# A change to a kernel

A Trainium2 kernel in raw Bass. Each change is traced through the code before it is run; then its result is given, and at the end why.

## The inputs

From the reference program:

~~~python
D_MODEL = 2048
BATCH = 1
SEQ = 256
DEPTH = 1
HEAD_DIM = 128
N_SB_HEADS = 8
N_NSA_HEADS = 8
N_NSA_KV = 2
NSA_GROUP = N_NSA_HEADS // N_NSA_KV
SB_WIDTH = N_SB_HEADS * HEAD_DIM
NSA_WIDTH = N_NSA_HEADS * HEAD_DIM
KV_WIDTH = N_NSA_KV * HEAD_DIM
MIX_WIDTH = SB_WIDTH + NSA_WIDTH
N_GATES = 3 * N_NSA_HEADS
IN_SPLITS = (SB_WIDTH, SB_WIDTH, SB_WIDTH, NSA_WIDTH, KV_WIDTH, KV_WIDTH, KV_WIDTH, KV_WIDTH, KV_WIDTH, KV_WIDTH, N_GATES)
IN_COLS = sum(IN_SPLITS)
Q_BLOCK = 128
CMP_BLOCK = 32
CMP_STRIDE = 16
CMP_HIDDEN = 256
SEL_BLOCK = 64
N_SELECT = 16
SEL_Q_CHUNK = 32
WINDOW = 512
N_BUCKETS = 32
MAX_DISTANCE = 128
PEER_HEADS = 8
PEER_N_KEYS = 128
PEER_N_EXPERTS = PEER_N_KEYS * PEER_N_KEYS
PEER_D_KEY = 256
PEER_TOPK = 16
PEER_TOKEN_CHUNK = 128
EPS = 1e-6
NEG = -1e30
BIG = 1e30
kernel_name = 'hybrid_sb_nsa_peer_layer'
_drawn_inputs = setup_inputs
def setup_inputs(seed: int = 0) -> dict:
    key = jax.random.key(seed)
    ks = jax.random.split(key, 19)
    f32 = jnp.float32
    L = DEPTH
    def nrm(k, shape, scale):
        return jax.random.normal(k, shape, f32) * scale
    def gain(k, shape):
        return 1.0 + 0.02 * jax.random.normal(k, shape, f32)
    return {
        'x': nrm(ks[0], (BATCH, SEQ, D_MODEL), 1.0),
        'norm1_g': gain(ks[1], (L, D_MODEL)),
        'w_in': nrm(ks[2], (L, D_MODEL, IN_COLS), D_MODEL ** -0.5),
        'cmp_pe': nrm(ks[3], (L, CMP_BLOCK, HEAD_DIM), 0.2),
        'cmp_k_w1': nrm(ks[4], (L, CMP_BLOCK * HEAD_DIM, CMP_HIDDEN), (CMP_BLOCK * HEAD_DIM) ** -0.5),
        'cmp_k_w2': nrm(ks[5], (L, CMP_HIDDEN, HEAD_DIM), CMP_HIDDEN ** -0.5),
        'cmp_v_w1': nrm(ks[6], (L, CMP_BLOCK * HEAD_DIM, CMP_HIDDEN), (CMP_BLOCK * HEAD_DIM) ** -0.5),
        'cmp_v_w2': nrm(ks[7], (L, CMP_HIDDEN, HEAD_DIM), CMP_HIDDEN ** -0.5),
        'q_norm_g': gain(ks[8], (L, HEAD_DIM)),
        'k_norm_g': gain(ks[9], (L, HEAD_DIM)),
        'rel_bias_table': nrm(ks[10], (N_BUCKETS, N_NSA_HEADS), 0.5),
        'sb_out_g': gain(ks[11], (L, SB_WIDTH)),
        'nsa_out_g': gain(ks[12], (L, NSA_WIDTH)),
        'w_out': nrm(ks[13], (L, MIX_WIDTH, D_MODEL), MIX_WIDTH ** -0.5),
        'norm2_g': gain(ks[14], (L, D_MODEL)),
        'peer_w_query': nrm(ks[15], (L, D_MODEL, PEER_HEADS * PEER_D_KEY), D_MODEL ** -0.5),
        'peer_sub_keys': nrm(ks[16], (L, PEER_HEADS, 2, PEER_N_KEYS, PEER_D_KEY // 2), (PEER_D_KEY // 2) ** -0.5),
        'peer_expert_u': nrm(ks[17], (L, PEER_N_EXPERTS, D_MODEL), D_MODEL ** -0.5),
        'peer_expert_v': nrm(ks[18], (L, PEER_N_EXPERTS, D_MODEL), 0.5),
    }
def setup_inputs(seed=0):
    import zlib
    import numpy as np
    out = dict(_drawn_inputs(seed))
    spreads = {}
    factors = {'q_norm_g': 3.388,
     'k_norm_g': 3.317,
     'sb_out_g': 28.928,
     'nsa_out_g': 29.453,
     'norm2_g': 16.037}
    for name, (base, spread) in spreads.items():
        noise = np.random.default_rng([zlib.crc32(name.encode()), seed]).standard_normal(out[name].shape)
        drawn = base * np.exp(spread * noise) if base else spread * noise
        out[name] = jnp.asarray(drawn.astype(out[name].dtype))
    for name, factor in factors.items():
        out[name] = (out[name] * factor).astype(out[name].dtype)
    return out
~~~

## The kernel

This version passes the check below. Parts that the changes do not touch are left out, as marked.

~~~python
from contextlib import ExitStack
import numpy as np
import concourse.bass as bass
from concourse import mybir
ALU = mybir.AluOpType
ACT = mybir.ActivationFunctionType
F32 = mybir.dt.float32
F32R = mybir.dt.float32r
U32 = mybir.dt.uint32
AX_X = mybir.AxisListType.X
P = 128
T = 256
D = 2048
TT = T // P
KC = D // P
HD = 128
NH = 8
NG = 2
GROUP = NH // NG
IN_COLS = 5656
EPS = 1e-6
NEG = -1e30
SCALE = HD ** -0.5
CMP_BLOCK, CMP_STRIDE, CMP_HIDDEN = 32, 16, 256
NC = (T - CMP_BLOCK) // CMP_STRIDE + 1
N_BUCKETS, MAX_DISTANCE = 32, 128
NKEYS = 128
TOPK = 16
HP = 2 * NH
NE = NKEYS * NKEYS
COL_QSB, COL_KSB, COL_VSB, COL_Q = 0, 1024, 2048, 3072
COL_KCMP, COL_VCMP, COL_KSLC, COL_VSLC, COL_KWIN, COL_VWIN, COL_GATE = 4096, 4352, 4608, 4864, 5120, 5376, 5632
N_GATES = IN_COLS - COL_GATE
G_NORM1, G_NORM2, G_MIX, G_Q, G_K, G_PE = 0, 16, 32, 48, 49, 50
G_ALL = G_PE + CMP_BLOCK
RAW = 4
SPLIT = 2
STEP = 1024
CHUNK = 512
W_IN_CHUNKS = COL_GATE // CHUNK
STEPS_PER_CHUNK = D * CHUNK // P // STEP
TAIL_STEPS = 2
TAIL_K = KC // TAIL_STEPS
W_CHUNKS = D // CHUNK
CMP_STEPS = 2 * CMP_BLOCK * HD * CMP_HIDDEN // P // STEP
CMP_L = STEP // CMP_HIDDEN
RAW_IN = 0
RAW_CMP = RAW_IN + W_IN_CHUNKS * STEPS_PER_CHUNK
RAW_OUT = RAW_CMP + CMP_STEPS
RAW_QUERY = RAW_OUT + W_CHUNKS * STEPS_PER_CHUNK
SP_IN = 0
SP_TAIL = SP_IN + W_IN_CHUNKS * STEPS_PER_CHUNK
SP_OUT = SP_TAIL + TAIL_STEPS
SP_QUERY = SP_OUT + W_CHUNKS * STEPS_PER_CHUNK
CH_IN, CH_TAIL, CH_OUT = 0, W_IN_CHUNKS, W_IN_CHUNKS + 1
CH_QUERY = CH_OUT + W_CHUNKS
BIAS_W = 512
BESIDE = 3
BESIDE_STEPS = BESIDE * STEPS_PER_CHUNK
FIRST_BESIDE = W_IN_CHUNKS - BESIDE
ROUNDS = 2 * NH // 2
BIG = 128 * T
HEADS = TT * NH
HEAD_OPS = 26
PICKS = HEADS * TOPK
RING = 6
LAG = 20
STEPS = PICKS + LAG
V_PE = 1024
DIAGS = 4
def u_place(m):
    return m + max(0, m - LAG)
def v_place(m):
    return m + min(PICKS, m + LAG + 1)
def v_before(g):
    return sum(v_place(m) < g for m in range(PICKS))
def bucket_onehot():
    dist = np.maximum(T - np.arange(BIAS_W), 0)
    exact = N_BUCKETS // 2
    ratio = np.log(np.maximum(dist, 1).astype(np.float32) / np.float32(exact)) / np.float32(np.log(MAX_DISTANCE / exact))
    large = np.minimum(exact + (ratio * (N_BUCKETS - exact)).astype(np.int32), N_BUCKETS - 1)
    bucket = np.where(dist < exact, dist, large)
    return (np.arange(N_BUCKETS)[:, None] == bucket[None, :]).astype(np.float32)
def layer(nc, x, norm1_g, w_in, cmp_pe, cmp_k_w1, cmp_k_w2, cmp_v_w1, cmp_v_w2, q_norm_g, k_norm_g,
          rel_bias_table, sb_out_g, nsa_out_g, w_out, norm2_g, peer_w_query, peer_sub_keys,
          peer_expert_u, peer_expert_v, onehot, out):
    with ExitStack() as ctx:
        def sb(name, shape, dt=F32):
            return ctx.enter_context(nc.sbuf_tensor(name, shape, dt))
        sems = {}
        def sem(name):
            if name not in sems:
                sems[name] = ctx.enter_context(nc.semaphore(name))
            return sems[name]
        bias_dram = nc.dram_tensor("bias_dram", [NH, P, BIAS_W + 1], F32, kind="Internal").ap()
        big = sb("big", [P, BIG])
        raw = sb("raw", [P, RAW, STEP])
        split_hi = sb("split_hi", [P, SPLIT, STEP], F32R)
        split_lo = sb("split_lo", [P, SPLIT, STEP], F32R)
# ... lines 100 to 111 left out
        ps = ctx.enter_context(nc.psum_tensor("ps", [P, 8, 512], F32))
        psf = ps[:, :, :].rearrange("p b n -> p (b n)")
        at = [0]
        def tiny(n):
            at[0] += n
            assert at[0] <= 320
            return small[:, at[0] - n:at[0]]
# ... lines 119 to 136 left out
        def part(n, at=None):
            a = at_big[0] if at is None else at
            at_big[0] = a + n
            assert a + n <= BIG
            return big[:, a:a + n]
        X = part(TT * D).rearrange("p (t d) -> p t d", t=TT)
        A_PROJ = TT * D
        PROJ = part(TT * IN_COLS).rearrange("p (t n) -> p t n", t=TT)
        MIX = part(TT * D).rearrange("p (t d) -> p t d", t=TT)
        A_XN = A_PROJ + TT * IN_COLS + TT * D
        XN = part(TT * D).rearrange("p (t d) -> p t d", t=TT)
        QKT = part(4 * 512, A_XN).rearrange("p (h n) -> p h n", h=4)
# ... lines 149 to 154 left out
        BIAS = part(NH * 384).rearrange("p (h n) -> p h n", h=NH)
        A_QT = at_big[0]
        QT = part(NH * T).rearrange("p (h n) -> p h n", h=NH)
        KT = part(2 * NG * T).rearrange("p (b g n) -> p b g n", b=2, g=NG)
        KVC = part(2 * NG * T).rearrange("p (b g n) -> p b g n", b=2, g=NG)
        W2S = part(512).rearrange("p (w n) -> p w n", w=4)
        neg_tri, neg_ones, before = part(P), part(P), part(P)
        cmp_p = KVC.rearrange("p b g n -> p (b g n)")[:, 0:16 * NC]
        SQ = big[:, A_QT:A_QT + 2048]
        SQK = big[:, A_QT + 2048:A_QT + 3072]
        gain_rows = MIX[:, 0, 1536:1536 + P]
        HG = big[:, A_XN:A_XN + 512].rearrange("p (v n) -> p v n", v=2)
        HGT = big[:, A_XN + 512:A_XN + 768].rearrange("p (w n) -> p w n", w=4)
        KCV = big[:, A_XN + 768:A_XN + 1280].rearrange("p (v g n) -> p v g n", v=2, g=NG)
        KCT = big[:, A_XN + 1280:A_XN + 1312].rearrange("p (g n) -> p g n", g=NG)
        KSQ = big[:, A_XN + 1312:A_XN + 1568].rearrange("p (g n) -> p g n", g=NG)
        GATES_T = big[0:N_GATES, A_XN + 1312:A_XN + 1568]
        BLK = PROJ[:, :, 0:CMP_BLOCK * 64].rearrange("p v (l n) -> p v l n", l=CMP_BLOCK)
        PCT = PROJ[:, 0, 0:2048].rearrange("p (b n) -> p b n", b=16)
        W_TAIL = MIX[:, 1, BIAS_W:BIAS_W + KC * N_GATES].rearrange("p (k n) -> p k n", k=KC)
        tail_raw = MIX[:, 1, BIAS_W:BIAS_W + KC * N_GATES]
        ROWB = MIX[0:NH, 0, 0:BIAS_W]
        TABLE = MIX[0:N_BUCKETS, 0, 1024:1024 + NH]
        ONEHOT = MIX[0:N_BUCKETS, 1, 0:BIAS_W]
        Q = part(TT * CHUNK, A_PROJ).rearrange("p (t n) -> p t n", t=TT)
        PQT = part(4 * T).rearrange("p (w n) -> p w n", w=4)
        SK = part(2048).rearrange("p (w n) -> p w n", w=HP)
        SKT = part(2048).rearrange("p (w n) -> p w n", w=HP)
        A_S = at_big[0]
        S = part(4096).rearrange("p (t w n) -> p t w n", t=TT, w=HP)
# ... lines 185 to 206 left out
        hi_done, split_done, split_free = sem("hi_done"), sem("split_done"), sem("split_free")
# ... lines 208 to 212 left out
        def row_here(eng, g):
            eng.wait_ge(gathered[g % RING], 16 * (g // RING + 1))
            return ring[g % RING]
        def turned_at(use, k):
            return (2 * KC // 4 + k % 4) * T if use == 1 and k < KC // 2 else k * T
        def loaded(eng, slot, g):
            eng.wait_ge(raw_loaded[slot], 16 * (g // RAW + 1))
        block = ctx.enter_context(nc.Block())
        @block.sync
        def _(sp):
            def load(slot, src, shape=None):
                dst = raw[:, slot, :]
                if shape:
                    dst = dst[:, 0:shape[0] * shape[1]].rearrange("p (a b) -> p a b", a=shape[0])
                sp.dma_start(dst, src).then_inc(raw_loaded[slot], 16)
            def chunk(src_k, c, signal, first):
                for s in range(STEPS_PER_CHUNK):
                    if first is not None or s >= RAW:
                        sp.wait_ge(signal, (0 if first is None else first) + s - (RAW if first is None else 0) + 1)
                    load(s % RAW, src_k[:, 2 * s:2 * s + 2, bass.ds(c * CHUNK, CHUNK)], (2, CHUNK))
            for t in range(TT):
                sp.dma_start(X[:, t, :], x_rows[:, t, :]).then_inc(sem(f"x_loaded{t}"), 16)
# ... lines 235 to 241 left out
            for v, w2 in enumerate((cmp_k_w2, cmp_v_w2)):
                sp.dma_start(W2S[:, 2 * v:2 * v + 2, :], w2[0].rearrange("(f p) n -> p f n", p=P)).then_inc(sem("w2_loaded"), 16)
            chunk(win_k, 0, split_done, None)
            with sp.Fori(1, W_IN_CHUNKS) as c:
                chunk(win_k, c, split_done, c * STEPS_PER_CHUNK - RAW)
            for s in range(CMP_STEPS):
                if s < RAW:
                    sp.wait_ge(split_done, SP_TAIL - RAW + s + 1)
                else:
                    sp.wait_ge(cmp_used, s - RAW + 1)
# ... lines 252 to 254 left out
            for s in range(RAW):
                sp.wait_ge(cmp_used, CMP_STEPS - RAW + s + 1)
                load(s, wout_k[:, 2 * s:2 * s + 2, 0:CHUNK], (2, CHUNK))
            for s in range(RAW, STEPS_PER_CHUNK):
                sp.wait_ge(split_done, SP_OUT + s - RAW + 1)
                load(s % RAW, wout_k[:, 2 * s:2 * s + 2, 0:CHUNK], (2, CHUNK))
            sp.wait_ge(sem("nsa_out"), 1)
            sp.dma_start(SK, peer_sub_keys[0].rearrange("h s n d -> n (h s) d")).then_inc(sem("keys_loaded"), 16)
            sp.dma_start(gain_row2, norm2_g.broadcast_to([P, D])).then_inc(sem("gain_row_loaded"), 16)
            with sp.Fori(1, W_CHUNKS) as c:
                chunk(wout_k, c, split_done, c * STEPS_PER_CHUNK + SP_OUT - RAW)
            with sp.Fori(0, W_CHUNKS) as c:
                chunk(wq_k, c, split_done, c * STEPS_PER_CHUNK + SP_QUERY - RAW)
            sp.wait_ge(sem("out_ready"), 1)
            sp.wait_ge(added, PICKS // 2)
# ... lines 270 to 276 left out
        def _(pool):
            made = sem("constants")
            pool.memset(ident[:], 0.0).then_inc(made, 1)
            pool.memset(neg_tri, -1.0).then_inc(made, 1)
            pool.memset(before, 1.0).then_inc(made, 1)
            pool.memset(neg_ones, -1.0).then_inc(made, 1)
            pool.memset(has_block, 1.0).then_inc(made, 1)
            pool.iota(iota[:], pattern=[[1, P]], base=0, channel_multiplier=0, allow_small_or_imprecise_dtypes=True).then_inc(made, 1)
            pool.memset(minus_half, -0.5).then_inc(made, 1)
            pool.wait_ge(made, 7)
            pool.affine_select(out=ident[:], in_=ident[:], compare_op=ALU.not_equal, fill=1.0, base=0,
                               pattern=[[-1, P]], channel_multiplier=1).then_inc(made, 1)
            pool.affine_select(out=neg_tri, in_=neg_tri, compare_op=ALU.is_ge, fill=0.0, base=0,
                               pattern=[[-1, P]], channel_multiplier=1).then_inc(made, 1)
            pool.affine_select(out=before, in_=before, compare_op=ALU.is_gt, fill=0.0, base=0,
                               pattern=[[1, P]], channel_multiplier=-1).then_inc(made, 1)
            pool.affine_select(out=has_block, in_=has_block, compare_op=ALU.is_ge, fill=0.0, base=1 - CMP_BLOCK,
                               pattern=[[0, 1]], channel_multiplier=1).then_inc(made, 1)
            def power(n, v):
                pool.wait_ge(sem("mean_square"), n)
                pool.tensor_tensor(v, v, minus_half[0:v.shape[0], 0:v.shape[1]], ALU.pow).then_inc(sem("inverse_rms"), 1)
            power(1, rstd[:, 0:TT])
            pool.wait_ge(sem("rows_turned"), 1)
            pool.memset(MIX[:, :, 1024:2048], 0.0).then_inc(sem("nsa_cleared"), 1)
            pool.wait_ge(sem("bias_rows"), 1)
            pool.dma_start(bias_dram[:, :, 0:BIAS_W], ROWB.unsqueeze(1).broadcast_to([NH, P, BIAS_W])).then_inc(sem("bias_stored"), 16)
            pool.wait_ge(sem("bias_stored"), 16)
            pool.dma_start(BIAS, bass.AP(tensor=bias_dram.tensor, offset=P, ap=[[BIAS_W, P], [P * (BIAS_W + 1), NH], [1, 384]])).then_inc(sem("bias_loaded"), 16)
            power(2, nrstd[:, 0:TT * NH])
            pool.wait_ge(sem("sb_turned"), 2)
            for v in range(2):
                pool.memset(PROJ[:, v, 0:CMP_BLOCK * 64], 0.0).then_inc(sem("blocks_cleared"), 1)
            power(3, nrstd[:, TT * NH:24])
            power(4, rstd[:, 0:TT])
            power(5, krstd[0:NC])
            power(6, rstd[:, TT:2 * TT])
            power(7, rstd[:, 0:TT])
            def ring_free(g):
                n = g - RING + 1
                if n - v_before(n) > 0:
                    pool.wait_ge(dotted, n - v_before(n))
                if v_before(n) > 0:
                    pool.wait_ge(added, v_before(n))
                    pool.wait_ge(pe_added, v_before(n))
            for m in range(STEPS):
                if m < PICKS:
                    g = u_place(m)
                    if m % TOPK == 0:
                        pool.wait_ge(head_step, (m // TOPK + 1) * HEAD_OPS)
                    ring_free(g)
                    pool.indirect_dma_start(ring[g % RING], None, u_table,
                                            bass.IndirectOffsetOnAxis(pick_row[:, m:m + 1], 0)).then_inc(gathered[g % RING], 16)
                if m >= LAG:
                    g = v_place(m - LAG)
                    ring_free(g)
                    pool.indirect_dma_start(ring[g % RING], None, v_table,
                                            bass.IndirectOffsetOnAxis(pick_row[:, m - LAG:m - LAG + 1], 0)).then_inc(gathered[g % RING], 16)
        @block.scalar
        def _(act):
            act_step = sem("act_step")
            steps = [0]
            def link(ins):
                steps[0] += 1
                ins.then_inc(act_step, 1)
                act.wait_ge(act_step, steps[0])
            def loaded_at(slot, uses):
                act.wait_ge(raw_loaded[slot], 16 * uses)
            def hi_steps(uses0, n0, a, b):
                for s in range(a, b):
                    loaded_at(s % RAW, uses0 + (s // RAW + 1))
                    act.wait_ge(split_free, n0 + s + 1)
                    act.activation(split_hi[:, s % SPLIT, :], raw[:, s % RAW, :], ACT.Copy).then_inc(hi_done, 1)
            def hi_product(raw0, n0, chunks):
                with act.Fori(0, chunks) as c:
                    hi_steps(c * 2 + raw0 // RAW, c * STEPS_PER_CHUNK + n0, SPLIT, STEPS_PER_CHUNK + SPLIT)
            def turned_hi(use, gain0, k0=0, k1=KC):
                for k in range(k0, k1):
                    if k % 2 == 0:
                        act.wait_ge(sem("rows_turned"), (KC // 2) * use + k // 2 + 1)
                    o = turned_at(use, k)
                    act.activation(ht[:, k, 0:T], psf[:, o:o + T], ACT.Copy,
                                   scale=gain_cols[:, gain0 + k:gain0 + k + 1]).then_inc(sem("ht_hi"), 1)
            def squares(src, dst):
                act.activation(XN[:, 1, 0:src.shape[1]], src, ACT.Square, accum_out=dst).then_inc(sem("act_squares"), 1)
            def scale_rows(n, src, a=0, b=D, r=1):
                act.wait_ge(sem("inverse_rms"), n)
                act.activation(XN[:, 1, a:b], src[:, 1, a:b], ACT.Copy, scale=rstd[:, r:r + 1]).then_inc(sem("rows_normed"), 1)
# ... lines 364 to 369 left out
            scale_rows(1, X)
            hi_steps(RAW_IN // RAW, SP_IN, 0, 1)
            turned_hi(0, G_NORM1, 0, 8)
            hi_steps(RAW_IN // RAW, SP_IN, 1, SPLIT)
            turned_hi(0, G_NORM1, 8, KC)
            hi_product(RAW_IN, SP_IN, FIRST_BESIDE)
            act.preload_act_table_set("natural_log_exp_and_others")
            for n in range(BESIDE_STEPS):
                g = FIRST_BESIDE * STEPS_PER_CHUNK + n
                if n >= SPLIT:
                    loaded(act, g % RAW, RAW_IN + g)
                    act.wait_ge(split_free, SP_IN + g + 1)
                    act.activation(split_hi[:, g % SPLIT, :], raw[:, g % RAW, :], ACT.Copy).then_inc(hi_done, 1)
                b = n // 12
                if n % 12 == 1:
# ... lines 385 to 399 left out
            for s in range(TAIL_STEPS):
                act.wait_ge(split_free, SP_TAIL + s + 1)
                act.activation(split_hi[:, s, 0:TAIL_K * N_GATES], tail_raw[:, s * TAIL_K * N_GATES:(s + 1) * TAIL_K * N_GATES], ACT.Copy).then_inc(hi_done, 1)
            act.wait_ge(split_free, SP_OUT + 2)
            act.activation(GATES_T, ps[0:N_GATES, 2, 0:T], ACT.Exp, scale=-1.0).then_inc(sem("gate_exp"), 1)
            def q_out(b):
                act.wait_ge(sem("q_turned"), b + 1)
                act.activation(QT.rearrange("p h n -> p (h n)")[:, b * 1024:(b + 1) * 1024], psf[:, 0:2 * 512], ACT.Copy,
                               scale=gain_cols[:, G_Q:G_Q + 1]).then_inc(sem("q_ready"), 1)
# ... lines 409 to 413 left out
            def round_exp(r):
                act.wait_ge(sem("ns_shifted"), r + 1)
                for h in range(2):
                    for t in range(TT):
                        v = T1r[:, r % 2, h, t * P:(1 + 2 * t) * P]
                        n = 2 * h + t
                        act.activation(v, v, ACT.Exp, bias=round_neg[:, r % 2, n:n + 1],
                                       accum_out=round_sum[:, r % 4, n:n + 1]).then_inc(sem("ns_exp"), 1)
            def round_turned(r):
                act.wait_ge(sem("ns_p_turned"), r + 1)
                if r >= 2:
                    act.wait_ge(sem("ns_pv"), r - 1)
                act.activation(T2r[:, r % 2].rearrange("p b n -> p (b n)"), psf[:, 4 * 512:4 * 512 + 6 * P], ACT.Copy).then_inc(sem("ns_pt"), 1)
            for r in range(ROUNDS + 1):
# ... lines 428 to 440 left out
                if r == 4:
                    hi_steps(RAW_OUT // RAW, SP_OUT, 0, SPLIT)
            act.wait_ge(sem("cmp_p_turned"), 1)
            act.activation(PCT[0:NC].rearrange("p b n -> p (b n)"), psf[0:NC, 0:2048], ACT.Copy).then_inc(sem("cmp_pt"), 1)
            def queries_turned(c):
                act.wait_ge(sem("pq_turned"), c + 1)
                if c:
                    act.wait_ge(sem("scores"), c)
                act.activation(PQT.rearrange("p w n -> p (w n)"), psf[:, 6 * 512:8 * 512], ACT.Copy).then_inc(sem("pq_ready"), 1)
            hi_steps(RAW_OUT // RAW, SP_OUT, SPLIT, SPLIT + 1)
            act.wait_ge(sem("nsa_out"), 1)
            squares(MIX[:, 1, 1024:2048], ssq[:, 3:4])
            hi_steps(RAW_OUT // RAW, SP_OUT, SPLIT + 1, SPLIT + 2)
            act.wait_ge(sem("act_squares"), 2)
            scale_rows(6, MIX, D // 2, D, 3)
            turned_hi(1, G_MIX, KC // 2, KC)
            hi_steps(RAW_OUT // RAW, SP_OUT, SPLIT + 2, STEPS_PER_CHUNK)
            for c in range(1, W_CHUNKS):
                for n in range(STEPS_PER_CHUNK):
                    if c == 2 and n == 2:
                        act.wait_ge(sem("keys_turned"), 1)
                        act.activation(SKT.rearrange("p w n -> p (w n)"), psf[:, 4 * 512:8 * 512], ACT.Copy).then_inc(sem("keys_ready"), 1)
                    hi_steps(c * 2 + RAW_OUT // RAW, c * STEPS_PER_CHUNK + SP_OUT, n, n + 1)
            hi_steps(RAW_QUERY // RAW, SP_QUERY, 0, SPLIT)
            scale_rows(7, X)
            turned_hi(2, G_NORM2)
            hi_steps(RAW_QUERY // RAW, SP_QUERY, SPLIT, STEPS_PER_CHUNK)
            queries_turned(0)
            def head_exp(n):
                v = pick_exp[:, n * TOPK:(n + 1) * TOPK]
                act.wait_ge(head_step, (n + 1) * HEAD_OPS)
                act.activation(v, v, ACT.Exp, accum_out=exp_sum[:, n:n + 1]).then_inc(sem("head_exp"), 1)
            def head_gelu(n):
                act.wait_ge(dotted, (n + 1) * TOPK)
                act.activation(pick_act[:, n * TOPK:(n + 1) * TOPK], pick_dot[:, n * TOPK:(n + 1) * TOPK],
                               ACT.Gelu_apprx_tanh).then_inc(sem("head_acted"), 1)
            def pick_diag(m):
                if m % TOPK == 0:
                    act.wait_ge(sem("head_weighted"), m // TOPK + 1)
                if m >= DIAGS:
                    act.wait_ge(pe_added, m - DIAGS + 1)
                act.activation(diag[:, m % DIAGS, :], ident[:, :], ACT.Copy, scale=pick_w[:, m:m + 1]).then_inc(sem("diag_made"), 1)
            head_exp(0)
            for m in range(STEPS):
                n, k = divmod(m, TOPK)
                if n + 1 < W_CHUNKS:
                    c = n + 1
                    if k < STEPS_PER_CHUNK:
                        hi_steps(c * 2 + RAW_QUERY // RAW, c * STEPS_PER_CHUNK + SP_QUERY, k, k + 1)
                    if k == 11:
                        queries_turned(c)
                if k == 12 and n + 1 < HEADS:
                    head_exp(n + 1)
                if k == 1 and 0 < n <= HEADS:
                    head_gelu(n - 1)
                if m >= LAG:
                    pick_diag(m - LAG)
        @block.vector
        def _(dve):
            dve_step = sem("dve_step")
            steps = [0]
            def link(ins):
                steps[0] += 1
                ins.then_inc(dve_step, 1)
                dve.wait_ge(dve_step, steps[0])
            def flag(name, n=1):
                dve.sem_inc(sem(name), n)
            def lo(slot, n, width=STEP):
                dve.wait_ge(hi_done, n + 1)
                dve.tensor_tensor(split_lo[:, slot % SPLIT, 0:width], raw[:, slot, 0:width],
                                  split_hi[:, slot % SPLIT, 0:width].bitcast(F32), ALU.subtract).then_inc(split_done, 1)
            norms = [0]
            def inverse_rms(dst, sums, n):
                norms[0] += 1
                dve.tensor_scalar(dst, sums, 1.0 / n, EPS, ALU.mult, ALU.add).then_inc(sem("mean_square"), 1)
                dve.wait_ge(sem("inverse_rms"), norms[0])
            def squares(src, dst, dump=None):
                if dump is None:
                    dump = XN[:, 0, 0:src.shape[1]]
                return dve.tensor_tensor_reduce(dump, src, src, 1.0, 0.0, ALU.mult, ALU.add, dst)
            def scale_rows(src, a=0, b=D, r=0):
                dve.tensor_scalar(XN[:, 0, a:b], src[:, 0, a:b], rstd[:, r:r + 1], None, ALU.mult).then_inc(sem("rows_normed"), 1)
            def turned_lo(use, gain0, k0=0, k1=KC):
                for k in range(k0, k1):
                    o = turned_at(use, k)
                    if k % 2 == 0:
                        dve.wait_ge(sem("ht_hi"), KC * use + k + 2)
                    dve.scalar_tensor_tensor(out=ht[:, k, T:2 * T], in0=psf[:, o:o + T],
                                             scalar=gain_cols[:, gain0 + k:gain0 + k + 1],
                                             in1=ht[:, k, 0:T].bitcast(F32), op0=ALU.mult,
                                             op1=ALU.subtract).then_inc(sem("ht_lo"), 1)
            def bank_pair(parity, width):
                return ps[:, 2 * parity:2 * parity + 2, 0:width]
            def to_proj(c, parity, n_end):
                dve.wait_ge(split_free, n_end + 2)
                dve.tensor_copy(PROJ[:, :, bass.ds(c * CHUNK, CHUNK)], bank_pair(parity, CHUNK)).then_inc(acc_free, 1)
            dve.wait_ge(sem("x_loaded0"), 16)
            link(squares(X[:, 0, :], ssq[:, 0:1]))
# ... lines 539 to 544 left out
            dve.memset(ROWB[:, T + 1:BIAS_W], NEG).then_inc(sem("bias_rows"), 1)
            lo(0, SP_IN)
            turned_lo(0, G_NORM1, 0, 8)
            lo(1, SP_IN + 1)
            turned_lo(0, G_NORM1, 8, KC)
            def in_chunk(c, parity, prev):
                for s in range(0 if prev else SPLIT, STEPS_PER_CHUNK):
                    lo(s % RAW, c * STEPS_PER_CHUNK + s + SP_IN)
                    if s == 1 and prev:
                        to_proj(c - 1, 1 - parity, c * STEPS_PER_CHUNK + SP_IN)
            q_rows = PROJ[:, :, COL_Q:COL_Q + NH * HD]
            gate = gates.rearrange("p (t h r) -> p t h r", t=TT, r=3)
            def q_squares(t):
                return dve.tensor_tensor(SQ[:, t * 1024:(t + 1) * 1024], q_rows[:, t, :], q_rows[:, t, :], ALU.mult)
            def k_squares():
                for b, col in enumerate((COL_KSLC, COL_KWIN)):
                    k_rows = PROJ[:, :, col:col + NG * HD]
                    ins = dve.tensor_tensor(SQK[:, b * 512:(b + 1) * 512].rearrange("p (t n) -> p t n", t=TT), k_rows, k_rows, ALU.mult)
                link(ins)
            def nsa_scales(a, b):
                link(dve.tensor_reduce(nssq[:, a:b], big[:, A_QT + a * HD:A_QT + b * HD].rearrange("p (h d) -> p h d", d=HD), AX_X, ALU.add))
                norms[0] += 1
                dve.tensor_scalar(nrstd[:, a:b], nssq[:, a:b], 1.0 / HD, EPS, ALU.mult, ALU.add).then_inc(sem("mean_square"), 1)
            def q_norm(t):
                v = q_rows[:, t, :].rearrange("p (h d) -> p h d", d=HD)
                dve.tensor_tensor(v, v, nrstd[:, t * NH:(t + 1) * NH].unsqueeze(2).broadcast_to([P, NH, HD]), ALU.mult)
            def k_norm():
                dve.wait_ge(sem("inverse_rms"), norms[0])
                for b, col in enumerate((COL_KSLC, COL_KWIN)):
                    for t in range(TT):
                        v = PROJ[:, t, col:col + NG * HD].rearrange("p (g d) -> p g d", d=HD)
                        o = 16 + b * 4 + t * NG
                        ins = dve.tensor_tensor(v, v, nrstd[:, o:o + NG].unsqueeze(2).broadcast_to([P, NG, HD]), ALU.mult)
                ins.then_inc(sem("nsa_normed"), 1)
            def blocks():
                pe = gain_cols[:, G_PE:G_ALL].unsqueeze(2).broadcast_to([P, CMP_BLOCK, NC])
                dve.wait_ge(sem("blocks_cleared"), 2)
                for v in range(2):
                    for g in range(NG):
                        src = KVC[:, v, g, :]
                        windows = bass.AP(tensor=src.tensor, offset=src.offset, ap=[list(src.ap[0]), [1, CMP_BLOCK], [CMP_STRIDE, NC]])
                        dve.tensor_tensor(BLK[:, v, :, 32 * g:32 * g + NC], windows, pe, ALU.add).then_inc(sem("blocks_ready"), 1)
            def diagonal(v):
                f = v.rearrange("p h (b n) -> p h b n", n=P)
                return [f[:, :, b, :] for b in (0, 2)]
            mask4 = before[:, :].unsqueeze(1).broadcast_to([P, 4, P])
            def sb_keys(b):
                dve.wait_ge(sem("sb_q"), b + 1)
                dve.tensor_copy(QKT[:, :, T:2 * T], ps[:, 4:8, T:2 * T]).then_inc(sem("sb_k"), 1)
            def sb_softplus(b):
                dve.wait_ge(sem("sb_ln"), b + 1)
                link(dve.scalar_tensor_tensor(out=T2, in0=ps[:, 4:8, 0:384], scalar=0.0, in1=T1, op0=ALU.max, op1=ALU.add))
                for v in diagonal(T2):
                    dve.tensor_tensor(v, v, mask4, ALU.mult).then_inc(sem("sb_softplus"), 1)
            def sb_weights(b):
                dve.wait_ge(sem("sb_exp"), b + 1)
                for v in diagonal(T1):
                    dve.scalar_tensor_tensor(out=v, in0=v, scalar=1.0, in1=mask4, op0=ALU.min, op1=ALU.mult).then_inc(sem("sb_a"), 1)
            def sb_out(b):
                dve.wait_ge(sem("sb_pv"), b + 1)
                dve.tensor_copy(MIX[:, :, b * 512:(b + 1) * 512].rearrange("p t (h d) -> p h t d", h=4),
                                ps[:, 4:6, :].rearrange("p b (h t d) -> p (b h) t d", h=2, t=TT)).then_inc(sem("sb_out"), 1)
# ... lines 607 to 642 left out
            for s in range(TAIL_STEPS):
                dve.wait_ge(hi_done, SP_TAIL + s + 1)
                w = TAIL_K * N_GATES
                dve.tensor_tensor(split_lo[:, s, 0:w], tail_raw[:, s * w:(s + 1) * w],
                                  split_hi[:, s, 0:w].bitcast(F32), ALU.subtract).then_inc(split_done, 1)
            dve.wait_ge(sem("kvc_ready"), 1)
            blocks()
# ... lines 650 to 705 left out
            for r in range(2, ROUNDS + 2):
# ... lines 707 to 722 left out
                if r == 7:
# ... lines 724 to 730 left out
                    link(dve.tensor_reduce(row_max, cpr, AX_X, ALU.max))
                    dve.tensor_tensor(cpr, cpr, row_max.unsqueeze(2).broadcast_to([P, 16, NC]), ALU.subtract).then_inc(sem("cmp_shifted"), 1)
                if r == 8:
                    dve.wait_ge(sem("cmp_exp"), 1)
# ... lines 735 to 758 left out
            def to_x1(c):
                dve.wait_ge(split_free, SP_OUT + (c + 1) * STEPS_PER_CHUNK + 2)
                v = X[:, :, c * CHUNK:(c + 1) * CHUNK]
                dve.tensor_tensor(v, v, bank_pair((CH_OUT + c) % 2, CHUNK), ALU.add).then_inc(sem("x1_ready"), 1)
                dve.wait_ge(sem("x1_ready"), c + 1)
                dve.sem_inc(acc_free, 1)
            def x1_squares(c):
                for t in range(TT):
                    ins = squares(X[:, t, c * CHUNK:(c + 1) * CHUNK], x1_ssq[:, t * W_CHUNKS + c:t * W_CHUNKS + c + 1],
                                  XN[:, 0, t * CHUNK:(t + 1) * CHUNK])
                if c == W_CHUNKS - 1:
                    link(ins)
# ... lines 771 to 789 left out
            def to_q(c):
                dve.wait_ge(split_free, SP_QUERY + (c + 1) * STEPS_PER_CHUNK + 2)
                if c:
                    dve.wait_ge(sem("pq_turned"), c)
                b = 4 if c else 0
                dve.tensor_copy(Q, ps[:, b:b + 2, :]).then_inc(acc_free, 1)
            def scores_out(c):
                dve.wait_ge(sem("scores"), c + 1)
                dve.tensor_copy(S[:, :, 4 * c:4 * c + 4, :], ps[:, 6:8, :].rearrange("p t (w n) -> p t w n", n=NKEYS)).then_inc(sem("scores_read"), 1)
            def head_part(head, part):
                def done(ins):
                    ins.then_inc(head_step, 1)
                def after(k):
                    dve.wait_ge(head_step, head * HEAD_OPS + k)
# ... lines 804 to 841 left out
                elif part == 7:
# ... lines 843 to 845 left out
                    done(dve.tensor_tensor(pick_exp[:, head * TOPK:(head + 1) * TOPK], head_best,
                                           head_best[:, 0:1].broadcast_to([P, TOPK]), ALU.subtract))
                    after(20)
                    done(dve.tensor_copy(head_abf, head_ab))
# ... lines 850 to 860 left out
            def pick_dot_of(m):
                row = row_here(dve, u_place(m))
                dve.tensor_tensor_reduce(row, row, XN[:, m // (PICKS // TT), :], 1.0, 0.0, ALU.mult, ALU.add,
                                         pick_dot[:, m:m + 1]).then_inc(dotted, 1)
            def head_weights(n):
                v = slice(n * TOPK, (n + 1) * TOPK)
                dve.wait_ge(sem("head_acted"), n + 1)
                dve.wait_ge(sem("exp_inverse"), n + 1)
                dve.scalar_tensor_tensor(out=pick_w[:, v], in0=pick_exp[:, v], scalar=exp_sum[:, n:n + 1], in1=pick_act[:, v],
                                         op0=ALU.mult, op1=ALU.mult).then_inc(sem("head_weighted"), 1)
            def pick_add(m):
                t = m // (PICKS // TT)
                row = row_here(dve, v_place(m))
                if m % TOPK == 0:
                    dve.wait_ge(sem("head_weighted"), m // TOPK + 1)
                if m:
                    dve.wait_ge(added, m)
                v = X[:, t, V_PE:D]
                dve.scalar_tensor_tensor(out=v, in0=row[:, V_PE:D], scalar=pick_w[:, m:m + 1], in1=v, op0=ALU.mult, op1=ALU.add).then_inc(added, 1)
            def tile_out(t):
                dve.wait_ge(pe_added, (t + 1) * PICKS // TT)
                v = X[:, t, 0:V_PE]
                dve.tensor_tensor(v, v, psf[:, t * V_PE:(t + 1) * V_PE], ALU.add).then_inc(sem("out_ready"), 1)
            for s in range(SPLIT, STEPS_PER_CHUNK):
                lo(s % RAW, SP_QUERY + s)
            to_q(0)
            scores_out(0)
            for part in range(10):
                head_part(0, part)
            dve.wait_ge(sem("rows_gained"), 1)
            for m in range(STEPS):
                n, k = divmod(m, TOPK)
                if n + 1 < W_CHUNKS:
                    c = n + 1
                    if k < STEPS_PER_CHUNK:
                        lo(k % RAW, SP_QUERY + c * STEPS_PER_CHUNK + k)
                    if k == 9:
                        to_q(c)
                    if k == 14:
                        scores_out(c)
                if m < PICKS:
                    pick_dot_of(m)
                if n + 1 < HEADS and k < 10:
                    head_part(n + 1, k)
                if m >= LAG:
                    if (m - LAG) % TOPK == 0:
                        j = (m - LAG) // TOPK
                        dve.wait_ge(sem("head_exp"), j + 1)
                        dve.reciprocal(exp_sum[:, j:j + 1], exp_sum[:, j:j + 1]).then_inc(sem("exp_inverse"), 1)
                        head_weights(j)
                    pick_add(m - LAG)
                if m == PICKS // TT + LAG + 2:
                    tile_out(0)
            tile_out(1)
        @block.tensor
        def _(pe):
            def turn_rows(use, normed, k0=0, k1=KC):
                pe.wait_ge(sem("rows_normed"), normed)
                for k in range(k0, k1):
                    for t in range(TT):
                        o = turned_at(use, k) + t * P
                        ins = pe.transpose(psf[:, o:o + P], XN[:, t, k * P:(k + 1) * P], ident[:, :])
                    if k % 2:
                        ins.then_inc(sem("rows_turned"), 1)
            def gemm_step(acc, slot, ks, width, n):
                pe.wait_ge(split_done, n + 1)
                for j, k in enumerate(ks):
                    w_h = split_hi[:, slot, j * width:(j + 1) * width]
                    w_l = split_lo[:, slot, j * width:(j + 1) * width]
                    for t in range(TT):
                        h_h = ht[:, k, t * P:(t + 1) * P]
                        h_l = ht[:, k, T + t * P:T + (t + 1) * P]
                        pe.matmul(acc[t], h_h, w_h, start=k == 0, stop=False)
                        pe.matmul(acc[t], h_h, w_l, start=False, stop=False)
                        ins = pe.matmul(acc[t], h_l, w_h, start=False, stop=k == KC - 1)
                ins.then_inc(split_free, 1)
            def rows_turned_lo(use, s):
                pe.wait_ge(sem("ht_lo"), KC * use + max(2 * s + 2, 4))
            def gemm_chunk(ch, parity, n0, use):
                pe.wait_ge(acc_free, ch + 1)
                acc = [ps[:, 2 * parity + t, :] for t in range(TT)]
                for s in range(STEPS_PER_CHUNK):
                    if parity == (CH_IN, CH_OUT, CH_QUERY)[use] % 2:
                        rows_turned_lo(use, s)
                    gemm_step(acc, s % SPLIT, (2 * s, 2 * s + 1), CHUNK, n0 + s)
            def turn_head(bank, o, col):
                for t in range(TT):
                    ins = pe.transpose(ps[:, bank, o + t * P:o + (t + 1) * P], PROJ[:, t, col:col + HD], ident[:, :])
                return ins
            def sb_turn(b):
                for h in range(4):
                    for s, col in enumerate((COL_QSB, COL_KSB)):
                        ins = turn_head(4 + h, s * T, col + (4 * b + h) * HD)
                ins.then_inc(sem("sb_turned"), 1)
            def sb_scores(b):
                pe.wait_ge(sem("sb_q"), b + 1)
                pe.wait_ge(sem("sb_k"), b + 1)
                for h in range(4):
                    pe.matmul(ps[:, 4 + h, 0:T], QKT[:, h, T:T + P], QKT[:, h, 0:T], start=True, stop=False, skip_group_check=True)
                    ins = pe.matmul(ps[:, 4 + h, T:T + P], QKT[:, h, T + P:2 * T], QKT[:, h, P:T], start=False, stop=False, skip_group_check=True)
                ins.then_inc(sem("sb_z"), 1)
            def sb_cumsum(b):
                pe.wait_ge(sem("sb_softplus"), 2 * b + 2)
                for h in range(4):
                    pe.matmul(ps[:, 4 + h, 0:T], neg_tri[:, :], T2[:, h, 0:T], start=False, stop=False, skip_group_check=True)
                    pe.matmul(ps[:, 4 + h, P:T], neg_ones[:, :], T2[:, h, T:T + P], start=False, stop=False, skip_group_check=True)
                    ins = pe.matmul(ps[:, 4 + h, T:T + P], neg_tri[:, :], T2[:, h, T:T + P], start=False, stop=True, skip_group_check=True)
                ins.then_inc(sem("sb_cumsum"), 1)
            def sb_values(b):
                pe.wait_ge(sem("sb_a"), 2 * b + 2)
                for h in range(4):
                    c = COL_VSB + (4 * b + h) * HD
                    o = ps[:, 4 + h // 2, (h % 2) * T:(h % 2 + 1) * T]
                    pe.matmul(o[:, 0:P], T1[:, h, 0:P], PROJ[:, 0, c:c + HD], start=True, stop=True)
                    pe.matmul(o[:, P:T], T1[:, h, P:T], PROJ[:, 0, c:c + HD], start=True, stop=False)
                    ins = pe.matmul(o[:, P:T], T1[:, h, T:T + P], PROJ[:, 1, c:c + HD], start=False, stop=True)
                ins.then_inc(sem("sb_pv"), 1)
            def compress(v, a, b):
                pe.wait_ge(sem("blocks_ready"), 2 * v + 2)
                for s in range(a, b):
                    g = v * CMP_STEPS // 2 + s
                    loaded(pe, g % RAW, RAW_CMP + g)
                    for j in range(CMP_L):
                        l = CMP_L * s + j
                        ins = pe.matmul(ps[0:64, 7, v * CMP_HIDDEN:(v + 1) * CMP_HIDDEN], BLK[:, v, l, :], raw[:, g % RAW, j * CMP_HIDDEN:(j + 1) * CMP_HIDDEN],
                                        start=l == 0, stop=l == CMP_BLOCK - 1)
                    ins.then_inc(cmp_used, 1)
            def turn_queries(b):
                for h in range(4):
                    ins = turn_head(h // 2, (h % 2) * T, COL_Q + (4 * b + h) * HD)
                ins.then_inc(sem("q_turned"), 1)
# ... lines 992 to 1028 left out
            for s in range(TAIL_STEPS):
                pe.wait_ge(split_done, SP_TAIL + s + 1)
                for j in range(TAIL_K):
                    k = TAIL_K * s + j
# ... lines 1033 to 1061 left out
            def round_scores(r):
                if r >= 2:
                    pe.wait_ge(sem("ns_shifted"), r - 1)
                for h in range(2):
                    hh = 2 * (r % 4) + h
                    bank = 2 * (r % 2) + h
                    pe.matmul(ps[:, bank, 0:P], QT[:, hh, 0:P], KT[:, r // 4, hh // GROUP, 0:P], start=True, stop=True)
                    ins = pe.matmul(ps[:, bank, P:3 * P], QT[:, hh, P:T], KT[:, r // 4, hh // GROUP, :], start=True, stop=True)
                ins.then_inc(sem("ns_s"), 1)
            def round_turn(r):
                pe.wait_ge(sem("ns_exp"), 4 * r + 4)
                if r:
                    pe.wait_ge(sem("ns_pt"), r)
                for j in range(6):
                    ins = pe.transpose(psf[:, 4 * 512 + j * P:4 * 512 + (j + 1) * P], T1r[:, r % 2, j // 3, (j % 3) * P:(j % 3 + 1) * P], ident[:, :])
                ins.then_inc(sem("ns_p_turned"), 1)
            def round_values(r):
                pe.wait_ge(sem("ns_pt"), r + 1)
                if r:
                    pe.wait_ge(sem("ns_out"), r)
                for h in range(2):
                    c = (COL_VSLC, COL_VWIN)[r // 4] + (2 * (r % 4) + h) // GROUP * HD
                    o = ps[:, 6, h * T:(h + 1) * T]
                    pe.matmul(o[:, 0:P], T2r[:, r % 2, 3 * h, :], PROJ[:, 0, c:c + HD], start=True, stop=True)
                    pe.matmul(o[:, P:T], T2r[:, r % 2, 3 * h + 1, :], PROJ[:, 0, c:c + HD], start=True, stop=False)
                    ins = pe.matmul(o[:, P:T], T2r[:, r % 2, 3 * h + 2, :], PROJ[:, 1, c:c + HD], start=False, stop=True)
                ins.then_inc(sem("ns_pv"), 1)
# ... lines 1089 to 1138 left out
            for n in range(STEPS_PER_CHUNK):
# ... lines 1140 to 1142 left out
                pe.wait_ge(sem("ht_lo"), KC + 2 * n + 2)
                gemm_step(acc, n % SPLIT, (2 * n, 2 * n + 1), CHUNK, SP_OUT + n)
            for c in range(1, W_CHUNKS):
                if c == 2:
                    pe.wait_ge(sem("keys_loaded"), 16)
# ... lines 1148 to 1153 left out
            def turn_chunk(c):
                pe.wait_ge(acc_free, 2 + CH_QUERY + c + 1)
                if c:
                    pe.wait_ge(sem("scores_read"), c)
                for w in range(4):
                    for t in range(TT):
                        ins = pe.transpose(psf[:, 6 * 512 + w * T + t * P:6 * 512 + w * T + (t + 1) * P],
                                           Q[:, t, w * P:(w + 1) * P], ident[:, :])
                ins.then_inc(sem("pq_turned"), 1)
            def chunk_scores(c):
                pe.wait_ge(sem("pq_ready"), c + 1)
                for t in range(TT):
                    for w in range(4):
                        ins = pe.matmul(ps[:, 6 + t, w * P:(w + 1) * P], PQT[:, w, t * P:(t + 1) * P], SKT[:, 4 * c + w, :],
                                        start=True, stop=True)
                ins.then_inc(sem("scores"), 1)
            def pick_add(m):
                t, k = divmod(m, PICKS // TT)
                row = row_here(pe, v_place(m))
                pe.wait_ge(sem("diag_made"), m + 1)
                for c in range(0, V_PE, 512):
                    ins = pe.matmul(psf[:, t * V_PE + c:t * V_PE + c + 512], diag[:, m % DIAGS, :], row[:, c:c + 512],
                                    start=k == 0, stop=k == PICKS // TT - 1)
                ins.then_inc(pe_added, 1)
            gemm_chunk(CH_QUERY, CH_QUERY % 2, SP_QUERY, 2)
            turn_chunk(0)
            chunk_scores(0)
            for m in range(STEPS):
                n, k = divmod(m, TOPK)
                if n + 1 < W_CHUNKS:
                    c = n + 1
                    if k < STEPS_PER_CHUNK:
                        gemm_step([ps[:, 4 + t, :] for t in range(TT)], k % SPLIT, (2 * k, 2 * k + 1), CHUNK,
                                  SP_QUERY + c * STEPS_PER_CHUNK + k)
                    if k == 10:
                        turn_chunk(c)
                    if k == 12:
                        chunk_scores(c)
                if m >= LAG:
                    pick_add(m - LAG)
_INS = ['x', 'norm1_g', 'w_in', 'cmp_pe', 'cmp_k_w1', 'cmp_k_w2', 'cmp_v_w1', 'cmp_v_w2', 'q_norm_g', 'k_norm_g',
        'rel_bias_table', 'sb_out_g', 'nsa_out_g', 'w_out', 'norm2_g', 'peer_w_query', 'peer_sub_keys',
        'peer_expert_u', 'peer_expert_v']
def kernel(**inputs):
    import numpy as _np
    import concourse.bacc as _bacc
    from concourse import mybir as _mybir
    from concourse.bass_utils import run_bass_kernel_spmd as _run
    nc = _bacc.Bacc("TRN2", target_bir_lowering=False, num_devices=1)
    arrays, args = {}, []
    for name in _INS:
        a = _np.ascontiguousarray(inputs[name])
        arrays[f"in_{name}"] = a
        args.append(nc.dram_tensor(f"in_{name}", a.shape, _mybir.dt.from_np(a.dtype), kind="ExternalInput").ap())
    a = bucket_onehot()
    arrays["bucket_onehot"] = a
    args.append(nc.dram_tensor("bucket_onehot", a.shape, _mybir.dt.from_np(a.dtype), kind="ExternalInput").ap())
    args.append(nc.dram_tensor("out_0", (1, T, D), _mybir.dt.float32, kind="ExternalOutput").ap())
    layer(nc, *args)
    r = _run(nc, [arrays], core_ids=[0])
    return r.results[0]["out_0"]
~~~

## The check

Each version is built for the chip and then run in the instruction-level simulator with its race detector on. The run must end, and the outputs must be finite and agree with the reference within bounds. A version can fail by a data race, a semaphore race, a deadlock, NaN or inf, wrong values, a read of memory that it has not written, or a refusal by the build. The simulator fills memory that was never written with NaN and refuses most reads of bytes that still belong to an earlier tile. The race detector takes semaphore waits and drains, with what follows from them, as order. Queue order serves between TensorE's matmuls and transposes, except in the row-tile case below; on another engine it does not order a compute instruction's write after an earlier compute instruction's read, whatever the distance. It also counts as data races, when nothing orders them, two engines on one PSUM bank and 32-partition quadrant, reads included; two matmuls from different row tiles of one tiling mode into one bank and quadrant; and two Pool instructions in which different Q7 cores both read or both write the same 16 partitions, the cores being counted from each operand's start partition. A wait on an engine's compute instruction covers its earlier compute instructions. Most reads of SBUF or PSUM bytes last written under another tensor's name are refused, padding included.

## Change 1, to the kernel above

~~~diff
--- before.py
+++ after.py
@@ -318,7 +318,14 @@
                 if v_before(n) > 0:
                     pool.wait_ge(added, v_before(n))
                     pool.wait_ge(pe_added, v_before(n))
+            def lo(c, s):
+                pool.wait_ge(hi_done, SP_QUERY + c * STEPS_PER_CHUNK + s + 1)
+                pool.tensor_tensor(split_lo[:, s % SPLIT, :], raw[:, s % RAW, :], split_hi[:, s % SPLIT, :].bitcast(F32),
+                                   ALU.subtract).then_inc(split_done, 1)
             for m in range(STEPS):
+                n, k = divmod(m, TOPK)
+                if n + 1 < W_CHUNKS and 4 <= k < 4 + STEPS_PER_CHUNK:
+                    lo(n + 1, k - 4)
                 if m < PICKS:
                     g = u_place(m)
                     if m % TOPK == 0:
@@ -485,9 +492,9 @@
                 n, k = divmod(m, TOPK)
                 if n + 1 < W_CHUNKS:
                     c = n + 1
-                    if k < STEPS_PER_CHUNK:
-                        hi_steps(c * 2 + RAW_QUERY // RAW, c * STEPS_PER_CHUNK + SP_QUERY, k, k + 1)
-                    if k == 11:
+                    if 3 <= k < 3 + STEPS_PER_CHUNK:
+                        hi_steps(c * 2 + RAW_QUERY // RAW, c * STEPS_PER_CHUNK + SP_QUERY, k - 3, k - 2)
+                    if k == 14:
                         queries_turned(c)
                 if k == 12 and n + 1 < HEADS:
                     head_exp(n + 1)
@@ -892,11 +899,9 @@
                 n, k = divmod(m, TOPK)
                 if n + 1 < W_CHUNKS:
                     c = n + 1
-                    if k < STEPS_PER_CHUNK:
-                        lo(k % RAW, SP_QUERY + c * STEPS_PER_CHUNK + k)
-                    if k == 9:
+                    if k == 13:
                         to_q(c)
-                    if k == 14:
+                    if k == 15:
                         scores_out(c)
                 if m < PICKS:
                     pick_dot_of(m)
@@ -1182,12 +1187,13 @@
                 n, k = divmod(m, TOPK)
                 if n + 1 < W_CHUNKS:
                     c = n + 1
-                    if k < STEPS_PER_CHUNK:
-                        gemm_step([ps[:, 4 + t, :] for t in range(TT)], k % SPLIT, (2 * k, 2 * k + 1), CHUNK,
-                                  SP_QUERY + c * STEPS_PER_CHUNK + k)
-                    if k == 10:
+                    s = k - 5
+                    if 0 <= s < STEPS_PER_CHUNK:
+                        gemm_step([ps[:, 4 + t, :] for t in range(TT)], s % SPLIT, (2 * s, 2 * s + 1), CHUNK,
+                                  SP_QUERY + c * STEPS_PER_CHUNK + s)
+                    if k == 13:
                         turn_chunk(c)
-                    if k == 12:
+                    if k == 14:
                         chunk_scores(c)
                 if m >= LAG:
                     pick_add(m - LAG)
~~~

### Trace

1. The hunks in order.
 - Pool: new `lo(c, s)` waits on `hi_done`, reads `raw[:, s % RAW]` and `split_hi[:, s % SPLIT]`, writes `split_lo[:, s % SPLIT]` and raises `split_done`. It is called for k = 4..11 of n = 0, 1, 2, ahead of the gathers.
 - ACT: `hi_steps` moves from k = 0..7 to k = 3..10 (s = k-3), and `queries_turned` from 11 to 14.
 - DVE: `lo` is dropped from the loop, `to_q` moves from 9 to 13, and `scores_out` from 14 to 15.
 - PE: `gemm_step` moves to k = 5..12 (s = k-5), `turn_chunk` to 13, and `chunk_scores` to 14. Banks 4 and 5 hold the gemm, banks 6 and 7 the turn and scores.

2. Constants. STEPS_PER_CHUNK = 8, SP_TAIL = 88, SP_OUT = 90, SP_QUERY = 122. Chunk 0 of the query product is steps 122..129 and remains with DVE. Pool takes 130..153: c = 1 at m = 4..11, c = 2 at m = 20..27, c = 3 at m = 36..43. All 24 steps are produced once. `to_q` waits for `split_free` at SP_QUERY + (c+1)*8 + 2, so that count sits 2 above the completed gemm steps.

3. Does `split_done` now mix increments of two engines? DVE raises it to 130 with step 129, and Pool raises it to 131 with step 130. If Pool's first could precede DVE's last, PE's wait for 130 would be ambiguous. Pool at m = 0 executes `pool.wait_ge(head_step, (m // TOPK + 1) * HEAD_OPS)`, value 26. DVE issues `head_part(0, ...)` after `to_q(0)`, which waits for `split_free` >= 132, so gemm 129 is complete and its wait for 130 already satisfied. SP's waits at 127..130 can be met only by DVE's counts, and 131 upward only with Pool's. Pool's own increments are spaced by the chain in step 4. The two sets are ordered.

4. Memory around a Pool step, taking step 132 (c = 1, s = 2, m = 6).
 - Read of `split_hi` slot 0: `pool.wait_ge(hi_done, 133)` covers ACT's write of step 132.
 - Read of raw slot 2: ACT waited on `raw_loaded` before that copy, so the Pool wait inherits the load.
 - Write of `split_lo` slot 0 against gemm 130: ACT waited `split_free` >= 133, which is 131 gemm steps done, 0..130. The same chain orders Pool's write after its own write of step 130, since gemm 130 waited for `split_done` 131.
 - First case, step 130 over DVE's step 128: the same chain, with gemm 128 done.
 - Last case, step 153 at m = 43: `hi_done` 154, `split_free` 154, gemm 151 done.

5. Reuse of raw. SP loads step n after `split_done` >= n-3, so the lo of step n-4 is complete. For n = 134 that is 131, Pool's step 130. That increment follows ACT's read of the same slot by `hi_done`. The use count in `loaded_at` depends on s, passed as k-3, so it is unchanged. Both readers are covered.

6. Operands on Pool. All three are SBUF, [128, 1024], starting at partition 0; PSUM is not involved. The dtypes are those DVE used: fp32 inputs and a float32r output. The Trainium skill's GPSIMD page lists tensor_tensor as an ordinary elementwise path computed in fp32, so `raw - hi` keeps its value. The skill does not say anything about a float32r output there; no printed rule refuses it. Each Q7 core serves its own 16 partitions for every operand, so adjacent Pool steps do not cross cores.

7. Deadlock in the first trips. Pool at m = 0..3 gathers after `head_step` 26. ACT at m = 3 makes hi 130 (`split_free` 131 already reached) and Pool at m = 4 makes lo 130. PE at m = 5 multiplies it; ACT at m = 5 needs that gemm for hi 132, and Pool uses hi 132 at m = 6. At k = 10 ACT's hi 137 needs gemm 135, done by PE at k = 10 from Pool's k = 9. Pool at k = 11 makes lo 137 and PE at k = 12 ends the chunk. Pool's gather 10 needs only `dotted` >= 5, well behind.

8. End of a chunk. DVE at 13 waits for gemm 137 (`split_free` 140) and `pq_turned` 1, then copies. PE at 13 waits for `acc_free`, turns, and raises `pq_turned` to 2. ACT at 14 copies and raises `pq_ready`, having passed `head_exp(1)` at k = 12, which needs head ops DVE issued by k = 9. PE at 14 scores; DVE at 15 reads. No engine waits for a later trip of another.

9. Middle trips with the lag, m = 20..27. PE at m = 20 runs `pick_add(0)`, needing v gather 0 and diag 0. That gather follows `lo(2, 0)` on Pool, which needs hi 138 from ACT at m = 19; that needs gemm 136, finished at m = 11. Diag 0 needs `head_weighted` 1 from DVE at m = 20, which needs gather u 20 and `head_gelu(0)` from ACT at m = 17 (`dotted` 16). None of these needs PE at m = 20. For m = 22, lo needs ACT at 21, hence gemm 138 on PE at 21, hence `pick_add(0)`; Pool at 20 and 21 supplies everything.
 Ring waits: Pool's u gather at m has g = 2m-20 and needs uses up to 2m-26, which are dot m-3 and the adds of trip m-4. At m = 29 DVE's `to_q(2)` needs PE at 28 and Pool at 27, while Pool at 27 needs DVE no later than 24. At m = 36, head 1's weights need ACT's trip 33 gelu, and ACT's hi precedes its diag in the same trip. No cycle forms.

10. PSUM. The next chunk's gemm has no `acc_free` wait, so could it overwrite banks 4 and 5 before DVE reads them? `turn_chunk(c)` at k = 13 waits for `acc_free` 2+16+c+1 = 19+c on PE before the k = 5 gemm of the next n. Banks 6 and 7: transpose, ACT read (`pq_ready`), scores, DVE read (`scores`), then the next turn waits for `scores_read`. Banks 0..3 for `pick_add` start at m = 20, after that queue's `acc_free` 19 covered `to_q(0)`.

11. Waits that left DVE. The removed `lo` also gave DVE a round trip through ACT and PE. Heads 4 onward never had such a wait in the loop, so scratch reuse between heads cannot rest on it; the inner lines of `head_part` are left out. `Q` rewrites remain under `pq_turned`, and `head_weights` under `head_exp` and `head_acted`.

12. Is S ready for its readers? Chunk c holds w = 4c..4c+3, heads 2c and 2c+1 if heads pair w in order. `scores_out(1)` at m = 15 precedes head 2 at m = 16 on DVE; `scores_out(3)` at m = 47 precedes head 6 at m = 80. Although one trip later, this stays ahead. Ring and diag already coexisted with live raw and split buffers, since gathers begin at m = 0 and diag at m = 20.

13. Weighing. The riskiest new access is Pool's write of `split_lo`, closed by ACT's `split_free` wait carried through `pool.wait_ge(hi_done, ...)`. The riskiest count is the handover of `split_done`, closed by the `head_step` wait. What remains is the builder's handling of a float32r result on Pool. The forecast is a pass.

Verdict before the run: it passes the check (chance of passing: 86 in 100).

### Result

The version passed the check. It also gave the right result on a Trainium2 chip.

## Why change 1 passed

A near version deadlocked:

~~~text
DeadlockException: Deadlock detected!
simulate(): machine quiescent with 31 timeline(s) still parked — deadlock:
  core 0 I-10547: parked on SemWait { wait: SyncWait { sync_type: semaphore, id: 105, ant_name: Some("split_done"), wait_mode: sem_ge_reg, wait_value: None, wait_reg: Some("SP_tmp_280") }, receive_overhead_ns: 0 }
  core 0 I-3978: parked on SemWait { wait: SyncWait { sync_type: semaphore, id: 106, ant_name: Some("split_free"), wait_mode: sem_ge_imm, wait_value: Some(145), wait_reg: None }, receive_overhead_ns: 8 }
[cut]
~~~

From that version to this one:

~~~diff
--- before.py
+++ after.py
@@ -493,7 +493,7 @@
                 if n + 1 < W_CHUNKS:
                     c = n + 1
-                    if k < STEPS_PER_CHUNK:
-                        hi_steps(c * 2 + RAW_QUERY // RAW, c * STEPS_PER_CHUNK + SP_QUERY, k, k + 1)
-                    if k == 13:
+                    if 3 <= k < 3 + STEPS_PER_CHUNK:
+                        hi_steps(c * 2 + RAW_QUERY // RAW, c * STEPS_PER_CHUNK + SP_QUERY, k - 3, k - 2)
+                    if k == 14:
                         queries_turned(c)
                 if k == 12 and n + 1 < HEADS:
@@ -900,5 +900,5 @@
                 if n + 1 < W_CHUNKS:
                     c = n + 1
-                    if k == 12:
+                    if k == 13:
                         to_q(c)
                     if k == 15:
@@ -1188,7 +1188,8 @@
                 if n + 1 < W_CHUNKS:
                     c = n + 1
-                    if k < STEPS_PER_CHUNK:
-                        gemm_step([ps[:, 4 + t, :] for t in range(TT)], k % SPLIT, (2 * k, 2 * k + 1), CHUNK,
-                                  SP_QUERY + c * STEPS_PER_CHUNK + k)
+                    s = k - 5
+                    if 0 <= s < STEPS_PER_CHUNK:
+                        gemm_step([ps[:, 4 + t, :] for t in range(TT)], s % SPLIT, (2 * s, 2 * s + 1), CHUNK,
+                                  SP_QUERY + c * STEPS_PER_CHUNK + s)
                     if k == 13:
                         turn_chunk(c)
~~~

The easiest place to break is the order of trips. At Pool's trip m the v gather has g = 2m-19, as long as u gathers still run (m < PICKS). `ring_free` then needs `pe_added` >= m-22, which PE raises in trip m-3. Pool's `lo` for step s sits at k = s+4, behind those gathers, so PE must not need it too early. `s = k - 5` puts the gemm one trip after Pool's lo, and ACT's `k - 3` puts the hi one trip before it.

The near version kept the gemm at k = s. PE at m = 20 ran gemm 142 (c = 2, s = 4) before `pick_add(0)`. It needed `split_done` 143, Pool's lo at m = 24. Pool at m = 23 has v gather g = 27, which needs `pe_added` >= 1, raised by `pick_add(0)`. That is the cycle.

ACT's hi 144 (s = 6, m = 22) waits for `split_free` 145, which is gemm 142 done; this matches I-3978. The `split_done` wait on register `SP_tmp_280` is likely a load loop of the sync engine.

The ACT shift is needed too: left at k = s, hi 140 at ACT's trip 18 would wait for gemm 138 at PE's trip 21, behind `pick_add(0)`, whose diag ACT makes at trip 20 (not run).

The rule is in-order waits on each queue; it comes from the code, and the two waits printed in the message agree with it; the wait on `pe_added` is not among them.

The trace in hindsight. Step 9 decided it: it ran the lagged trips and found no cycle. It worked out only the u gather's ring bound. The v gather's bound, PE's trip m-3, is the tighter one and the one the near version broke, and it also holds here. The result settles the doubt in steps 6 and 13 over a float32r result on Pool: it builds, and the version was right on the chip. Step 11 rested on the left-out lines of `head_part`, and step 12 on a guess at how heads pair the w index; the pass is consistent with both.

To carry over. When a producer moves to a queue that also waits for ring slots, compute for each trip which consumer trip frees the slot. Then check that the consumer does not need that producer's later output before freeing it, beginning with the first lagged trip.
